# A change to a kernel

A Trainium2 kernel in raw Bass for eight cores. Each change is traced through the code before it is run; then its result is given, and at the end why.

## The inputs

From the reference program:

~~~python
D_MODEL = 1024
BATCH = 4
SEQ = 4096
DEPTH = 4
DEC_BATCH = 8
DEC_SEQ = 32
PAST_LEN = 1024
CHUNK = 64
N_MIXERS = 2
N_SGU_LAYERS = (DEPTH + 1) // 2
N_CONV_LAYERS = DEPTH // 2
SGU_CHUNK = 128
SGU_HEADS = 4
D_SGU_FFN = 6 * D_MODEL
D_SGU = D_SGU_FFN // 2
SGU_HEAD_DIM = D_SGU // SGU_HEADS
CONV_WIDTH = 31
CONV_STATE = CONV_WIDTH - 1
D_FF = -(-8 * D_MODEL // (3 * 256)) * 256
RMS_EPS = 1e-6
LN_EPS = 1e-5
kernel_name = "streaming_gmlp_conformer_conv_hybrid"
def setup_inputs(seed: int = 0) -> dict:
    key = jax.random.key(seed)
    ks = jax.random.split(key, 32)
    f32 = jnp.float32
    def nrm(k, shape, scale):
        return jax.random.normal(k, shape, f32) * scale
    def gain(k, shape):
        return 1.0 + 0.02 * jax.random.normal(k, shape, f32)
    return {
        "x_prompt": nrm(ks[0], (BATCH, SEQ, D_MODEL), 1.0),
        "x_sample": nrm(ks[1], (DEC_BATCH, DEC_SEQ, D_MODEL), 1.0),
        "state_conv": nrm(ks[2], (N_CONV_LAYERS, DEC_BATCH, CONV_STATE, D_MODEL), 0.5),
        "norm_mix_g": gain(ks[3], (DEPTH, D_MODEL)),
        "norm_ffn_g": gain(ks[4], (DEPTH, D_MODEL)),
        "norm_final_g": gain(ks[5], (D_MODEL,)),
        "sgu_w_in": nrm(ks[6], (N_SGU_LAYERS, D_MODEL, D_SGU_FFN), D_MODEL ** -0.5),
        "sgu_b_in": nrm(ks[7], (N_SGU_LAYERS, D_SGU_FFN), 0.02),
        "sgu_ln_g": gain(ks[8], (N_SGU_LAYERS, D_SGU)),
        "sgu_ln_b": nrm(ks[9], (N_SGU_LAYERS, D_SGU), 0.02),
        "sgu_w_s": nrm(ks[10], (N_SGU_LAYERS, SGU_HEADS, SGU_CHUNK, SGU_CHUNK), 0.5 * SGU_CHUNK ** -0.5),
        "sgu_b_s": gain(ks[11], (N_SGU_LAYERS, SGU_HEADS, SGU_CHUNK)),
        "sgu_w_out": nrm(ks[12], (N_SGU_LAYERS, D_SGU, D_MODEL), D_SGU ** -0.5),
        "sgu_b_out": nrm(ks[13], (N_SGU_LAYERS, D_MODEL), 0.02),
        "conv_w_pw1": nrm(ks[14], (N_CONV_LAYERS, D_MODEL, 2 * D_MODEL), D_MODEL ** -0.5),
        "conv_b_pw1": nrm(ks[15], (N_CONV_LAYERS, 2 * D_MODEL), 0.02),
        "conv_w_dw": nrm(ks[16], (N_CONV_LAYERS, CONV_WIDTH, D_MODEL), CONV_WIDTH ** -0.5),
        "conv_b_dw": nrm(ks[17], (N_CONV_LAYERS, D_MODEL), 0.02),
        "conv_ln_g": gain(ks[18], (N_CONV_LAYERS, D_MODEL)),
        "conv_ln_b": nrm(ks[19], (N_CONV_LAYERS, D_MODEL), 0.02),
        "conv_w_pw2": nrm(ks[20], (N_CONV_LAYERS, D_MODEL, D_MODEL), D_MODEL ** -0.5),
        "conv_b_pw2": nrm(ks[21], (N_CONV_LAYERS, D_MODEL), 0.02),
        "ffn_w_gate": nrm(ks[22], (DEPTH, D_MODEL, D_FF), D_MODEL ** -0.5),
        "ffn_w_up": nrm(ks[23], (DEPTH, D_MODEL, D_FF), D_MODEL ** -0.5),
        "ffn_w_down": nrm(ks[24], (DEPTH, D_FF, D_MODEL), D_FF ** -0.5),
    }
~~~

## The kernel

This version passes the check below. Parts that the changes do not touch are left out, as marked.

~~~python
import numpy as np
from contextlib import ExitStack
import concourse.bass as bass
import concourse.mybir as mybir
from concourse.bass_utils import run_bass_kernel_spmd
F32 = mybir.dt.float32
BF16 = mybir.dt.bfloat16
AF = mybir.ActivationFunctionType
ALU = mybir.AluOpType
NCORES = 8
D = 1024
KC = 8
DEPTH = 4
DSGU = 3072
DFF = 2816
ST_COLS = [(0, 1152), (1152, 1088)]
T_ALL = 2240
MAIN1 = 1024
# ... lines 19 to 25 stand in the diff
SLOT = 4096
NSLOT = 3
NUG = 8
PP_LAYOUT = {}
_off = 0
for _name, _n in [("mixg", 32), ("ffng", 32), ("fing", 8), ("binu", 48), ("lng", 48), ("lnb", 48),
                  ("bout", 16), ("bpw1", 32), ("bdwq", 64), ("clng", 16), ("clnb", 16),
# ... lines 33 to 37 left out
    def then_inc(self, sem, n):
        return self
# ... lines 40 to 59 left out
    def wait_ge(self, sem, value):
        if self.raw is not None and self.seen.get(sem.name, 0) < value:
            self.seen[sem.name] = value
            self.raw.wait_ge(sem, value)
# ... lines 64 to 69 left out
    def tick(self, key):
        self.n += self.step
        self.value[key] = self.n
        return self.sem, self.step
    def at(self, key):
        return self.sem, self.value.get(key, 0)
    def last(self):
        return self.sem, self.n
def build_program():
    nc = bass.Bass("TRN2", target_bir_lowering=False)
    def din(name, shape):
        return nc.dram_tensor(name, list(shape), F32, kind="ExternalInput").ap()
    def dout(name, shape):
        return nc.dram_tensor(name, list(shape), F32, kind="ExternalOutput").ap()
# ... lines 84 to 105 left out
    d_in = nc.dram_tensor("glu_by_phase", [KC, 128, 4, max(NT)], BF16, kind="Internal").ap()
    d_out = nc.dram_tensor("conv_by_phase", [KC, 4, 128, max(NO)], F32, kind="Internal").ap()
    with ExitStack() as es:
# ... lines 109 to 112 left out
        BIG = sb("BIG", [128, 30720], BF16)
        AUX = sb("AUX", [128, 15872], BF16)
        RING = sb("RING", [128, NSLOT, SLOT], BF16)
        SQ = sb("SQ", [128, 2, KC, 384], BF16)
        FT = sb("FT", [128, 6, 384], F32)
# ... lines 118 to 126 left out
        TAIL = sb("TAIL", [128, 2, KC * 4, 8], BF16)
        STATS = sb("STATS", [128, 10, 6, 6], F32)
        MV = sb("MV", [128, 10, 2], F32)
        SC = sb("SC", [128, 4, 10], F32)
        EPS = sb("EPS", [128, 2], F32)
        FLAG = sb("FLAG", [128, 1], F32)
        ps = es.enter_context(nc.psum_tensor("ps", [128, 8, 512], F32))
        VS = SQ[:].rearrange("p a k n -> p (a k n)")[:, 0:2 * DSGU].bitcast(F32)
        VN = BIG[:, 0:10 * DSGU].rearrange("p (c n) -> p c n", n=DSGU)
# ... lines 136 to 141 stand in the diff
        SQL = SQ[:].rearrange("p a k n -> p (a k n)")[:, 0:5 * 1120].rearrange("p (c n) -> p c n", n=1120)
        YS = [AUX[:, 0:6144].bitcast(F32).rearrange("p (c n) -> p c n", n=384),
              AUX[:, 6144:12288].bitcast(F32).rearrange("p (c n) -> p c n", n=384),
              BIG[:, 0:6144].bitcast(F32).rearrange("p (c n) -> p c n", n=384)]
        UG = AUX[:, 0:NUG * 1152].rearrange("p (c n) -> p c n", n=1152)
        BV = AUX[:, 9216:9216 + 2 * DSGU].bitcast(F32)
        CB = BV.rearrange("p (c n) -> p c n", n=128)
# ... lines 149 to 157 stand in the diff
        def squares_of(kc):
            return SQL[:, kc] if kc < 5 else SQE[:, kc - 5]
        def pcol(name, idx):
            o = PP_LAYOUT[name] + idx
            return PPS[:, o:o + 1]
        def count(name, step=1):
            return Count(nc, es, name, step)
        c_mm = count("mm_done")
        c_sq = count("squares")
# ... lines 167 to 173 left out
        c_tail = count("tail_copied")
        c_cc = count("conv_evicted")
        c_lna = count("ln_scalars_act")
# ... lines 177 to 181 left out
        c_glu = count("glu")
# ... lines 183 to 188 left out
        c_vs = count("v_sample")
        c_cb = count("mix_bias")
        c_mixf = count("mix_affine")
        c_gated = count("u_gated")
        c_padz = count("pad_zeroed")
        c_flag = count("glu_flagged")
        c_cs = count("conv_bf16")
# ... lines 196 to 201 stand in the diff
        d_y = {(tt, kc): count("d_y%d_%d" % (tt, kc), 16) for tt in range(3) for kc in range(KC)}
        d_ring = [count("d_ring%d" % i, 16) for i in range(NSLOT)]
# ... lines 204 to 210 stand in the diff
        d_bv = [count("d_bv%d" % i, 16) for i in range(6)]
        d_gb = [count("d_gb0", 16), count("d_gb1", 16)]
        d_v = count("d_vout", 16)
# ... lines 214 to 220 stand in the diff
        load_no = {}
        load_parts = {}
        last_group = {}
        def bank(key):
            return group_no[key] % 8
        def tiles_of(st):
            T = ST_COLS[st][1]
# ... lines 228 to 274 left out
        def conv_cols(st, tt):
            first = ([0, 64, 160], [0, 96, 192])[st]
            return first[tt], (first + [NO[st]])[tt + 1] - first[tt]
        def out_parts(st, tt, c0, n):
            nm = whole(st, tt, n)
            parts = [(c0, nm, conv_cols(st, tt)[0])]
# ... lines 281 to 283 left out
        LN_MEAN, LN_RSTD = (0, 1, 4), (2, 3, 5)
# ... lines 285 to 292 left out
        def wait_bank(e, key):
            g = len(group_no)
            group_no[key] = g
            if g - 8 in freed_by:
                e.wait_ge(*freed_by[g - 8])
            return g % 8
# ... lines 299 to 307 left out
        def pe_stats(e, st, site, tiles, tt):
            c0, n = tiles[tt]
            key = ("norm", st, site, tt)
            b = wait_bank(e, key)
            for kc in range(KC):
                e.wait_ge(*c_sq.at((st, site, tt, kc)))
                mm = e.matmul(ps[:, b, 0:n], lhsT=ONES[:, :], rhs=SQ[:, tt % 2, kc, 0:n],
                              start=(kc == 0), stop=(kc == KC - 1))
            mm.then_inc(*c_mm.tick(key))
        def ring_view(s, off, kc, n):
            return RING[:, s or 0, off:off + kc * n].rearrange("p (k n) -> p k n", n=n)
        def pe_sgu(e, st, layer, t_v, tiles):
# ... lines 320 to 322 left out
            for nb in range(6):
                for i, (ci, cc0, rows, tt) in enumerate(chunks):
                    if nb == 0 and i == 2:
                        pe_stats(e, st, site, t_v, 2)
# ... lines 327 to 334 left out
                    mm.then_inc(*c_mm.tick(key))
                    if nb == 1 and i == 0:
                        pe_rowsum(e, st, l)
            for what, idx in SGU_ORDER:
# ... lines 339 to 342 left out
                else:
                    for m, tt in wo_order(idx):
                        if idx == 3 and tt > 0 and m == 3:
                            pe_stats(e, st, ("f", layer), tiles, tt - 1)
                        pe_wo(e, st, l, idx, tiles, m, tt)
        def pe_rowsum(e, st, l):
# ... lines 349 to 354 left out
            mm.then_inc(*c_mm.tick(key))
        def pe_u(e, st, l, dc, tiles):
            for tt, (c0, n) in enumerate(tiles):
# ... lines 358 to 365 left out
                mm.then_inc(*c_mm.tick(key))
        def pe_mix(e, st, l, dc, tiles, chunks):
            hd = dc // 6
            for tt, (c0, n) in enumerate(tiles):
# ... lines 370 to 375 left out
                mm.then_inc(*c_mm.tick(key))
        def pe_wo(e, st, l, hd, tiles, m, tt):
# ... lines 378 to 383 left out
            for kc in range(6):
                dc = hd * 6 + kc
                e.wait_ge(*c_gated.at((st, l, dc, tt)))
                mm = e.matmul(ps[:, b, 0:n], lhsT=w[:, kc, off:off + 128], rhs=UG[:, dc % NUG, c0:c0 + n],
                              start=(kc == 0), stop=(kc == 5))
            mm.then_inc(*c_mm.tick(key))
        def pe_conv(e, st, layer, tiles_c1, tiles):
            l = layer // 2
            site = ("m", layer)
            for m2 in range(4):
                for tt, (c0, n) in enumerate(tiles_c1):
                    for j in range(2):
                        m = m2 * 2 + j
                        if m == 1 and tt == 0:
                            pe_stats(e, st, site, tiles_c1, 2)
                        for half in range(2):
# ... lines 400 to 407 left out
                            mm.then_inc(*c_mm.tick(key))
            for gi in range(32):
                kc, g = gi // 4, gi % 4
                key = ("conv", st, l, gi)
                b = wait_bank(e, key)
                e.wait_ge(*d_xi[kc % 2].at((st, l, kc)))
# ... lines 414 to 436 stand in the diff
            w = ring_view(s, 0, 8, 512)
            off = (m % 4) * 128
            e.wait_ge(*c_hc.at((st, l, kc, tt)))
            mm = e.matmul(ps[:, b, 0:n], lhsT=w[:, kc, off:off + 128], rhs=hA[:, kc, c0:c0 + n],
                          start=(kc == 0), stop=(kc == KC - 1))
            if kc == KC - 1:
                mm.then_inc(*c_mm.tick(key))
        def pe_ln(e, st, l, tt, q, kc, b):
            t0, k = conv_cols(st, tt)
            if q == 0:
                e.wait_ge(*c_cs.at((st, l, kc)))
                src = CB16[st][:, kc]
            else:
                e.wait_ge(*c_sq.at((st, ("ln", l), kc)))
                src = squares_of(kc)[:, 0:4 * NO[st]]
            mm = e.matmul(ps[:, b, 0:4 * k].rearrange("p (q n) -> p q n", q=4), lhsT=ONES[:, :],
                          rhs=src.rearrange("p (q n) -> p q n", q=4)[:, :, t0:t0 + k],
                          start=(kc == 0), stop=(kc == KC - 1))
            if kc == KC - 1:
                mm.then_inc(*c_mm.tick(("ln", st, l, tt, q)))
        def pe_ffn(e, st, layer, tiles):
            site = ("f", layer)
            for mb in range(11):
                for tt, (c0, n) in enumerate(tiles):
                    for j in range(2):
                        if mb == 0 and tt == 0 and j == 1:
                            pe_stats(e, st, site, tiles, 2)
                        for half in range(2):
                            key = ("gu", st, layer, mb * 2 + j, tt, half)
                            b = wait_bank(e, key)
                            s = wait_weights(e, ("wgu", st, layer, mb), key)
# ... lines 468 to 472 left out
                            mm.then_inc(*c_mm.tick(key))
            for m, tt in DOWN_ORDER:
                if m == KC - 1 and tt > 0:
                    pe_stats(e, st, next_site(("f", layer)), tiles, tt - 1)
# ... lines 477 to 481 left out
                for kc in range(22):
                    e.wait_ge(*c_glu.at(("a", st, layer, kc, tt)))
                    mm = e.matmul(ps[:, b, 0:n], lhsT=w[:, kc, :], rhs=A_[:, kc, c0:c0 + n],
                                  start=(kc == 0), stop=(kc == 21))
                mm.then_inc(*c_mm.tick(key))
        def prog_pe(e):
            e.wait_ge(*c_cst.at("ones"))
            for st in range(NST):
                plan, t_final = tiles_of(st)
                pe_stats(e, st, ("m", 0), plan[0][0], 0)
                pe_stats(e, st, ("m", 0), plan[0][0], 1)
# ... lines 493 to 499 left out
                pe_stats(e, st, ("z", DEPTH), t_final, 2)
        def act_square(e, st, site, tiles, tt, kc):
            c0, n = tiles[tt]
            if tt == 2:
                e.wait_ge(*c_mm.at(("norm", st, site, 0)))
            wait_x(e, st, site, kc, tt)
            e.activation(out=SQ[:, tt % 2, kc, 0:n], in_=xA[:, kc, c0:c0 + n],
                         func=AF.Square).then_inc(*c_sq.tick((st, site, tt, kc)))
        def act_rstd(e, st, site, tiles, tt):
            c0, n = tiles[tt]
            key = ("norm", st, site, tt)
            e.wait_ge(*c_mm.at(key))
# ... lines 512 to 514 left out
            e.activation(out=FT[:, tt % 2, 0:n], in_=ps[:, bank(key), 0:n], func=AF.Ln, scale=1.0 / D,
# ... lines 516 to 518 left out
            e.activation(out=FT[:, 2 + tt % 2, 0:n], in_=FT[:, tt % 2, 0:n], func=AF.Exp,
                         scale=-0.5).then_inc(*c_rstd.tick((st, site, tt)))
        def act_norm_by_tile(e, st, site, tiles, first=0, end=3):
# ... lines 522 to 528 left out
        def act_sgu(e, st, layer, t_v, tiles):
# ... lines 530 to 534 left out
            for nb in range(6):
                for i, (ci, cc0, rows, tt) in enumerate(chunks):
# ... lines 537 to 544 left out
                    if nb == 1 and i == 0:
                        rs = ("rs", st, l)
                        e.wait_ge(*c_mm.at(rs))
                        e.wait_ge(*c_wsm.at((st, l, 3)))
                        e.activation(out=RSB, in_=ps[:, bank(rs), :], func=AF.Copy).then_inc(*c_rs.tick(rs))
# ... lines 550 to 557 left out
            for dc in range(24):
                for tt, (c0, n) in enumerate(tiles):
                    key = ("u", st, l, dc, tt)
                    e.wait_ge(*c_mm.at(key))
                    if dc < NUG:
                        e.wait_ge(*c_vg.at(("v", st, l, 5, chunks[-1][0])))
                    else:
                        e.wait_ge(*c_mm.at(("wo", st, l, (dc - NUG) // 6, KC - 1, tt)))
                    e.activation(out=UG[:, dc % NUG, c0:c0 + n], in_=ps[:, bank(key), 0:n], func=AF.Gelu_apprx_tanh,
                                 bias=pcol("binu", l * 24 + dc)).then_inc(*c_ug.tick(key))
                    free_bank(key, c_ug.at(key))
            if st == 1:
                e.wait_ge(*d_v.at(l))
            act_norm_by_tile(e, st, ("f", layer), tiles)
        def act_conv(e, st, layer, tiles_c1, tiles):
# ... lines 573 to 579 stand in the diff
                             func=AF.Copy).then_inc(*c_past.tick(("sample", st, l)))
            for m2 in range(4):
                for tt, (c0, n) in enumerate(tiles_c1):
                    for j in range(2):
                        m = m2 * 2 + j
                        key = ("pw1", st, l, m, tt, 1)
                        e.wait_ge(*c_mm.at(key))
                        e.wait_ge(*c_glu.at(c_gate.n - 1))
# ... lines 588 to 608 stand in the diff
            act_ln_mean(e, st, l, 1)
            act_ln_rstd(e, st, l, 0)
            act_ln_mean(e, st, l, 2)
            act_ln_rstd(e, st, l, 1)
            act_ln_rstd(e, st, l, 2)
            act_silu(e, st, l, tiles, 0)
# ... lines 615 to 618 left out
        def wait_conv_out(e, st, l, kc):
            e.wait_ge(*d_co[kc % 2].at((st, l, kc)))
        def act_conv_square(e, st, l, kc):
            wait_conv_out(e, st, l, kc)
            e.activation(out=squares_of(kc)[:, 0:4 * NO[st]], in_=CC[st][:, kc, :],
                         func=AF.Square).then_inc(*c_sq.tick((st, ("ln", l), kc)))
        def act_ln_mean(e, st, l, tt):
            t0, k = conv_cols(st, tt)
            n = 4 * k
            key = ("ln", st, l, tt, 0)
            mean, rstd = FT[:, LN_MEAN[tt], 0:n], FT[:, LN_RSTD[tt], 0:n]
            e.wait_ge(*c_mm.at(key))
            e.activation(out=mean, in_=ps[:, bank(key), 0:n], func=AF.Copy,
                         scale=1.0 / D).then_inc(*c_lna.tick((st, l, tt, "mean")))
            e.activation(out=rstd, in_=ps[:, bank(key), 0:n], func=AF.Square,
                         scale=1.0 / D).then_inc(*c_lna.tick((st, l, tt, "mean2")))
            free_bank(key, c_lna.at((st, l, tt, "mean2")))
        def act_ln_rstd(e, st, l, tt):
            t0, k = conv_cols(st, tt)
            rstd = FT[:, LN_RSTD[tt], 0:4 * k]
            e.wait_ge(*c_lnd.at((st, l, tt, "var")))
            e.activation(out=rstd, in_=rstd, func=AF.Ln, bias=EPS[:, 1:2]).then_inc(
                *c_lna.tick((st, l, tt, "log")))
            e.wait_ge(*c_lna.at((st, l, tt, "log")))
            e.activation(out=rstd, in_=rstd, func=AF.Exp, scale=-0.5).then_inc(
                *c_lna.tick((st, l, tt, "rstd")))
        def act_silu(e, st, l, tiles, tt):
            c0, n = tiles[tt]
            for kc in range(KC):
                e.wait_ge(*c_lnm.at((st, l, tt, kc)))
                for col, w, t0 in out_parts(st, tt, c0, n):
                    h = e.activation(out=hA[:, kc, col:col + w].rearrange("p (t q) -> p q t", q=4),
                                     in_=CC[st][:, kc, :].rearrange("p (q n) -> p q n", q=4)[:, :, t0:t0 + w // 4],
                                     func=AF.Silu, scale=pcol("clng", l * 8 + kc), bias=pcol("clnb", l * 8 + kc))
                h.then_inc(*c_hc.tick((st, l, kc, tt)))
        def act_ffn(e, st, layer, tiles):
            for mb in range(11):
                for tt, (c0, n) in enumerate(tiles):
                    for j in range(2):
                        key = ("gu", st, layer, mb * 2 + j, tt, 0)
                        e.wait_ge(*c_mm.at(key))
                        e.wait_ge(*c_glu.at(c_gate.n - 1))
                        e.activation(out=FT[:, 4 + c_gate.n % 2, 0:n], in_=ps[:, bank(key), 0:n],
# ... lines 662 to 699 left out
        def dve_h(e, st, site, tiles, tt, kcs):
            kind, layer = site
            c0, n = tiles[tt]
            e.wait_ge(*c_rstd.at((st, site, tt)))
            if kind == "z" and st == 1:
                e.wait_ge(*d_cst[0].at(1))
                e.wait_ge(*d_cst[1].at(1))
            for kc in kcs:
                wait_x(e, st, site, kc, tt)
                e.scalar_tensor_tensor(
                    out=YS[tt][:, kc, 0:n] if kind == "z" else hA[:, kc, c0:c0 + n], in0=xA[:, kc, c0:c0 + n],
                    scalar=pcol(GAIN[kind], (layer % DEPTH) * KC + kc), in1=FT[:, 2 + tt % 2, 0:n],
                    op0=ALU.mult, op1=ALU.mult).then_inc(*c_h.tick((st, site, tt, kc)))
        def dve_sgu_first(e, st, l):
            e.wait_ge(*d_ws.at((st, l)))
            e.wait_ge(*d_const[1].at("mask"))
            if (st, l) != (0, 0):
                e.wait_ge(*c_mm.at(("mix", st if l else 0, 1 - l, 23, 2)))
# ... lines 718 to 720 left out
        def dve_sgu(e, st, layer, t_v, tiles):
# ... lines 722 to 727 left out
            for g, (nb, i, ci, cc0, rows, tt) in enumerate(groups):
# ... lines 729 to 731 left out
                e.wait_ge(*c_mm.at(key))
                e.wait_ge(*d_bv[nb].at((st, l)))
# ... lines 734 to 757 left out
            for hd in range(4):
                for mc in range(6):
                    dc = hd * 6 + mc
                    for tt, (c0, n) in enumerate(tiles):
                        key = ("mix", st, l, dc, tt)
                        par = c_mixf.n % 2
                        e.wait_ge(*c_mm.at(key))
                        e.wait_ge(*c_cb.at((st, l, dc)))
                        if c_gated.n >= 2:
                            e.wait_ge(c_gated.sem, c_gated.n - 1)
                        parts = mix_parts(st, c0, n)
                        for w in (32, 128):
                            at = [p[0] for p in parts if p[4] == w]
                            if at:
                                i0 = parts[0][3] if w == 32 else 0
                                a, k = at[0], len(at)
                                mf = e.scalar_tensor_tensor(
                                    out=FT[:, 4 + par, a:a + k * w].rearrange("p (a i) -> p a i", i=w),
# ... lines 776 to 783 left out
                        e.tensor_tensor(out=UG[:, dc % NUG, c0:c0 + n], in0=FT[:, 4 + par, 0:n],
                                        in1=UG[:, dc % NUG, c0:c0 + n],
                                        op=ALU.mult).then_inc(*c_gated.tick((st, l, dc, tt)))
# ... lines 787 to 790 left out
                for m, tt in wo_order(hd):
                    if hd == 3 and tt > 0 and 3 <= m < 7:
                        dve_h(e, st, ("f", layer), tiles, tt - 1, (2 * m - 6, 2 * m - 5))
                    dve_wo(e, st, layer, tiles, hd, m, tt)
            dve_h(e, st, ("f", layer), tiles, 2, range(KC))
# ... lines 796 to 807 left out
        def dve_cb(e, st, l, hd):
            e.wait_ge(*c_vb.at(("v", st, l, 2 if hd < 2 else 5, 9 if st == 1 else 8)))
            e.wait_ge(*c_rs.at(("rs", st, l)))
            e.wait_ge(*d_bs.at((st, l)))
# ... lines 812 to 815 left out
        def dve_wo(e, st, layer, tiles, hd, m, tt):
# ... lines 817 to 819 left out
            e.wait_ge(*c_mm.at(key))
# ... lines 821 to 840 left out
        def dve_conv(e, st, layer, tiles_c1, tiles):
            l = layer // 2
            glu0 = c_glu.n
            e.wait_ge(*c_mm.at(("dn", st, layer - 1, KC - 1, 2)))
            if st == 0 and l == 1:
                e.memset(GSTA[st][:, :, 0:8], 0.0).then_inc(*c_padz.tick((st, l)))
            for m2 in range(4):
                for tt, (c0, n) in enumerate(tiles_c1):
                    for j in range(2):
# ... lines 850 to 853 left out
                        f = 4 + c_glu.n % 2
                        e.wait_ge(*c_gate.at(("pw1", st, l, m, tt, 1)))
                        e.wait_ge(*c_mm.at(key))
                        t0 = (c0 - 96) // 4 if st == 0 else 8 + c0 // 4
                        last = e.scalar_tensor_tensor(
                            out=GST[st][:, m, :, t0:t0 + nm // 4],
                            in0=ps[:, b, 0:nm].rearrange("p (t r) -> p r t", r=4), scalar=pcol("bpw1", l * 16 + m),
                            in1=FT[:, f, 0:nm].rearrange("p (t r) -> p r t", r=4), op0=ALU.add, op1=ALU.mult)
                        if n > nm:
                            e.scalar_tensor_tensor(
                                out=GST[st][:, m, :, 280:288],
                                in0=ps[:, b, nm:nm + 32].rearrange("p (t r) -> p r t", r=4),
                                scalar=pcol("bpw1", l * 16 + m),
                                in1=FT[:, f, nm:nm + 32].rearrange("p (t r) -> p r t", r=4),
# ... lines 868 to 872 left out
                            e.scalar_tensor_tensor(
                                out=CST[:, m, 0:30], in0=ps[:, b, main_end - 30:main_end],
                                scalar=pcol("bpw1", l * 16 + m), in1=FT[:, f, main_end - 30:main_end],
                                op0=ALU.add, op1=ALU.mult)
                            last = e.scalar_tensor_tensor(
                                out=CST[:, m, 30:62], in0=ps[:, b, nm:nm + 32], scalar=pcol("bpw1", l * 16 + m),
                                in1=FT[:, f, nm:nm + 32], op0=ALU.add, op1=ALU.mult)
                        last.then_inc(*c_glu.tick(c_glu.n + 1))
                        c_glu.value[("pd", st, l, m, tt)] = c_glu.n
                        if n > nm:
                            c_glu.value[("pds", st, l, m)] = c_glu.n
                        free_bank(key, c_glu.at(("pd", st, l, m, tt)))
                        if (st, l, tt) == (0, 0, 0):
                            e.wait_ge(*c_glu.at(("pd", st, l, m, tt)))
# ... lines 887 to 899 stand in the diff
            dve_ln_var(e, st, l, 1)
            dve_ln_sub(e, st, l, 0, range(3, KC))
            dve_ln_var(e, st, l, 2)
            dve_ln_mul(e, st, l, 0, range(KC))
            for m in range(KC):
                dve_ln_sub(e, st, l, 1, (m,))
# ... lines 906 to 918 stand in the diff
            if gi >= NTW:
                e.wait_ge(*c_mm.at(("conv", st, l, gi - NTW)))
            e.tensor_tensor(out=TW[:, gi % NTW].rearrange("p d (c q) -> p d c q", q=4),
                            in0=WTG[:, gi].to_broadcast([128, 9, 32, 4]), in1=SAMEB.to_broadcast([128, 9, 32, 4]),
# ... lines 923 to 930 stand in the diff
            c0, n = tiles[tt]
            key = ("pw2", st, l, m, tt)
            e.wait_ge(*c_mm.at(key))
            e.wait_ge(*c_x.at(("ffn", st, layer - 1, m, tt)))
            e.scalar_tensor_tensor(
                out=xA[:, m, c0:c0 + n], in0=ps[:, bank(key), 0:n], scalar=pcol("bpw2", l * 8 + m),
# ... lines 937 to 939 left out
        def dve_ln_var(e, st, l, tt):
            t0, k = conv_cols(st, tt)
            n = 4 * k
            key = ("ln", st, l, tt, 1)
            var = FT[:, LN_RSTD[tt], 0:n]
            e.wait_ge(*c_mm.at(key))
            e.wait_ge(*c_lna.at((st, l, tt, "mean2")))
            e.scalar_tensor_tensor(out=var, in0=ps[:, bank(key), 0:n], scalar=1.0 / D, in1=var,
                                   op0=ALU.mult, op1=ALU.subtract).then_inc(*c_lnd.tick((st, l, tt, "var")))
            free_bank(key, c_lnd.at((st, l, tt, "var")))
        def dve_ln_sub(e, st, l, tt, kcs):
            t0, k = conv_cols(st, tt)
            mean = FT[:, LN_MEAN[tt], 0:4 * k].rearrange("p (q n) -> p q n", q=4)
            for kc in kcs:
                c = CC[st][:, kc, :].rearrange("p (q n) -> p q n", q=4)[:, :, t0:t0 + k]
                e.wait_ge(*c_sq.at((st, ("ln", l), kc)))
                e.wait_ge(*c_cs.at((st, l, kc)))
                e.wait_ge(*c_lna.at((st, l, tt, "mean")))
                e.tensor_tensor(out=c, in0=c, in1=mean, op=ALU.subtract).then_inc(*c_lns.tick((st, l, tt, kc)))
        def dve_ln_mul(e, st, l, tt, kcs):
            t0, k = conv_cols(st, tt)
# ... lines 961 to 967 stand in the diff
            for mb in range(11):
                for tt, (c0, n) in enumerate(tiles):
                    for j in range(2):
                        mc = mb * 2 + j
                        key = ("gu", st, layer, mc, tt, 1)
                        e.wait_ge(*c_mm.at(key))
                        e.wait_ge(*c_gate.at(("gu", st, layer, mc, tt, 0)))
                        if layer % 2 == 0:
                            e.wait_ge(*c_mm.at(("mix", st, layer // 2, 23, 2)))
                        else:
                            e.wait_ge(*c_hc.at((st, layer // 2, KC - 1, 2)))
                        e.tensor_tensor(out=A_[:, mc, c0:c0 + n], in0=ps[:, bank(key), 0:n],
                                        in1=FT[:, 4 + c_glu.n % 2, 0:n], op=ALU.mult).then_inc(
                                            *c_glu.tick(c_glu.n + 1))
                        c_glu.value[("a", st, layer, mc, tt)] = c_glu.n
                        free_bank(key, c_glu.at(("a", st, layer, mc, tt)))
# ... lines 984 to 986 left out
            for m, tt in DOWN_ORDER:
                if m == KC - 1 and tt > 0:
                    dve_h(e, st, site, tiles, tt - 1, range(4))
                c0, n = tiles[tt]
                key = ("dn", st, layer, m, tt)
                e.wait_ge(*c_mm.at(key))
# ... lines 993 to 996 left out
                if m == KC - 1 and tt > 0:
                    dve_h(e, st, site, tiles, tt - 1, range(4, KC))
            if layer == DEPTH - 1:
                e.wait_ge(*c_mm.at(("dn", st, layer, KC - 1, 2)))
            dve_h(e, st, site, tiles, 2, range(KC))
        def prog_dve(e):
# ... lines 1003 to 1009 left out
            for st in range(NST):
                plan, t_final = tiles_of(st)
                dve_sgu_first(e, st, 0)
                for tt in range(3):
                    dve_h(e, st, ("m", 0), plan[0][0], tt, range(KC))
# ... lines 1015 to 1021 left out
        def ring_load(e, key, parts):
            r = len(load_no)
            load_no[key] = r
            s = r % NSLOT
            if r >= NSLOT:
                before = [k for k, i in load_no.items() if i == r - NSLOT][0]
                e.wait_ge(*c_mm.at(last_group.get(before)))
            off = 0
            for src in parts:
                k, n = src.shape
# ... lines 1032 to 1037 stand in the diff
                    l = layer // 2
                    if layer % 2 == 0:
                        for nb in range(6):
                            ring_load(e, ("wv", st, l, nb), [w_in[l, :, DSGU + nb * 512:DSGU + (nb + 1) * 512]])
                        for what, idx in SGU_ORDER:
                            if what == "u" and idx % 2 == 0:
                                ring_load(e, ("wu", st, l, idx // 2), [w_in[l, :, idx * 128:idx * 128 + 256]])
# ... lines 1045 to 1048 left out
                    else:
                        if st + l > 0:
                            e.wait_ge(*c_tw.at((st if l else 0, 1 - l, 31)))
                        e.dma_start(out=WT[:], in_=wt_d[l]).then_inc(*d_wt.tick((st, l)))
                        for m2 in range(4):
                            ring_load(e, ("wp1", st, l, m2), [w_pw1[l, :, m2 * 256:(m2 + 1) * 256],
                                                              w_pw1[l, :, D + m2 * 256:D + (m2 + 1) * 256]])
# ... lines 1056 to 1061 stand in the diff
                        ring_load(e, ("wd", st, layer, m), [w_down[layer, :, m * 128:(m + 1) * 128]])
        def sp_sgu(e, st, l):
            layer = 2 * l
            first = (st, l) == (0, 0)
            ps_, pl_ = (st, 0) if l else (0, 1)
            if first:
                e.wait_ge(*c_cst.at("same"))
            else:
                e.wait_ge(*c_cb.at((ps_, pl_, 23)))
            e.dma_start(out=WSF[:], in_=wsT_d[l]).then_inc(*d_ws.tick((st, l)))
            e.dma_start(out=BSB[:].rearrange("p h i -> p (h i)"),
                        in_=bs_d[l].partition_broadcast(128)).then_inc(*d_bs.tick((st, l)))
            if not first:
                e.wait_ge(*c_mm.at(("conv", ps_, pl_, 31)))
                e.wait_ge(*c_gated.at((ps_, pl_, 23, 2)))
# ... lines 1077 to 1085 left out
            if st == 1:
# ... lines 1087 to 1092 left out
                        e.dma_start(out=GB[0:32, q, :],
                                    in_=row[l, nb * 512:(nb + 1) * 512].partition_broadcast(32)).then_inc(
                                        *d_gb[q].tick((l, nb)))
                e.wait_ge(*c_vs.at((st, l, 5, 1)))
                e.dma_start(out=vout[l], in_=VS[0:32, :]).then_inc(*d_v.tick(l))
        def sp_bias(e, st, l, nb):
            e.dma_start(out=BV[:, nb * 512:(nb + 1) * 512],
# ... lines 1100 to 1124 stand in the diff
            e.wait_ge(*c_flag.at((st, l, kc, 0)))
            e.wait_ge(*c_padz.at((st, l)))
            e.wait_ge(*c_past.at(("prompt", st, l)))
            e.wait_ge(*c_past.at(("sample", st, l)))
            if st == 1:
                e.wait_ge(*c_glu.at(("pds", st, l, kc)))
            if kc > 0:
                e.wait_ge(*d_gi.at((st, l, kc - 1)))
# ... lines 1133 to 1141 stand in the diff
            e.dma_start(out=PPS[:], in_=pp_d).then_inc(*d_const[0].tick("pp"))
            e.dma_start(out=MASK[:], in_=mask_d).then_inc(*d_const[1].tick("mask"))
            e.dma_start(out=WSF[:, 0, :], in_=same_d).then_inc(*d_const[2].tick("same"))
            e.dma_start(out=FLAG[:], in_=flag_d).then_inc(*d_const[3].tick("flag"))
            e.dma_start(out=PASTF[:], in_=pastT).then_inc(*d_const[4].tick("pastf"))
            for st in range(NST):
                g0, T = ST_COLS[st]
                for tt, (c0, n) in enumerate([(0, 384), (384, 384), (768, T - 768)]):
                    for kc in range(KC):
                        if st == 1:
                            e.wait_ge(*c_h.at((0, ("z", DEPTH), tt, kc)))
                            e.wait_ge(*c_sq.at((0, ("z", DEPTH), tt, kc)))
# ... lines 1154 to 1166 left out
            for c in list(d_y.values()) + d_cst + [d_v]:
# ... lines 1168 to 1286 left out
~~~

## The check

Each version is built for the chip and then run in the instruction-level simulator with its race detector on. The run must end, and the outputs must be finite and agree with the reference within bounds. A version can fail by a data race, a semaphore race, a deadlock, NaN or inf, wrong values, a read of memory that it has not written, or a refusal by the build. The simulator fills memory that was never written with NaN and refuses most reads of bytes that still belong to an earlier tile.

## Change 1, to the kernel above

~~~diff
--- before.py
+++ after.py
@@ -19,7 +19,7 @@
 OWN = [(0, 2080), (2080, 4096)]
 NT = [264, 288]
 NO = [256, 280]
-NTW = 7
+NTW = 9
 NST = 2
 RMS_EPS = 1e-6
 LN_EPS = 1e-5
@@ -136,6 +136,7 @@
         A_ = BIG[:, 0:22 * 1152].rearrange("p (c n) -> p c n", n=1152)
         GST = [BIG[:, 0:KC * 4 * n].rearrange("p (c r n) -> p c r n", c=KC, r=4) for n in NT]
         GSTA = [BIG[:, 0:KC * 4 * n].rearrange("p (c n) -> p c n", n=n) for n in NT]
+        XT = [BIG[:, 0:KC * 4 * n].rearrange("p (c g n) -> p c g n", c=KC, g=4) for n in NT]
         CB16 = [BIG[:, 0:KC * 4 * NT[i]].rearrange("p (c n) -> p c n", c=KC)[:, :, 0:4 * NO[i]] for i in range(2)]
         CC = [BIG[:, 9216:9216 + 2 * KC * 4 * n].bitcast(F32).rearrange("p (c n) -> p c n", c=KC) for n in NO]
         SQE = BIG[:, 27136:27136 + 3 * 1120].rearrange("p (c n) -> p c n", n=1120)
@@ -149,9 +150,8 @@
         VT = AUX[:, 0:3 * 1024].bitcast(F32).rearrange("p (c n) -> p c n", n=512)
         GB = FT[:, 0:3, :].rearrange("p a n -> p (a n)")[:, 0:1024].rearrange("p (c n) -> p c n", n=512)
         RSB = WSF[:].rearrange("p h i -> p (h i)")
-        XT = AUX[:, 0:2304].rearrange("p (b g n) -> p b g n", b=2, g=4)
-        CO = AUX[:, 2304:6784].bitcast(F32).rearrange("p (b g n) -> p b g n", b=2, g=4)
-        TW = AUX[:, 6784:6784 + NTW * 1152].rearrange("p (b d m) -> p b d m", b=NTW, d=9)
+        CO = AUX[:, 0:4480].bitcast(F32).rearrange("p (b g n) -> p b g n", b=2, g=4)
+        TW = AUX[:, 4480:4480 + NTW * 1152].rearrange("p (b d m) -> p b d m", b=NTW, d=9)
         CST = AUX[:, 14880:14880 + 2 * KC * 62].bitcast(F32).rearrange("p (c n) -> p c n", n=62)
         WTG = WT[:].rearrange("p (g d x q) -> p g d x q", g=32, d=9, x=1)
         SAMEB = SAME[:].rearrange("p (x c q) -> p x c q", x=1, q=4)
@@ -196,6 +196,7 @@
         c_tw = count("conv_weights")
         c_lnd = count("ln_scalars_dve")
         c_lns = count("ln_sub")
+        c_lnp = count("ln_sub_pool")
         c_lnm = count("ln_mul")
         d_const = [count("d_const%d" % i, 16) for i in range(5)]
         d_x = {(tt, kc): count("d_x%d_%d" % (tt, kc), 16) for tt in range(3) for kc in range(KC)}
@@ -204,7 +205,7 @@
         d_wt = count("d_wt", 16)
         d_xi = [count("d_xi%d" % i, 16) for i in range(2)]
         d_gi = count("d_glu_out", 16)
-        d_cw = count("d_conv_out", 16)
+        d_cw = [count("d_conv_out%d" % i, 16) for i in range(2)]
         d_co = [count("d_co%d" % i, 16) for i in range(2)]
         d_ws = count("d_ws", 16)
         d_bs = count("d_bs", 16)
@@ -214,7 +215,7 @@
         d_cst = [count("d_cst0", 16), count("d_cst1", 16)]
         every = [c_mm, c_sq, c_ln, c_rstd, c_vg, c_ug, c_rs, c_gate, c_past, c_tail, c_cc, c_lna,
                  c_hc, c_cst, c_wsm, c_vb, c_vln, c_vrs, c_h, c_glu, c_x, c_vst, c_vsc, c_vn, c_vs, c_cb, c_mixf,
-                 c_gated, c_padz, c_flag, c_cs, c_tw, c_lnd, c_lns, c_lnm, d_ws, d_bs, d_v, d_wt, d_gi, d_cw] + d_bv + d_xi + d_co \
+                 c_gated, c_padz, c_flag, c_cs, c_tw, c_lnd, c_lns, c_lnp, c_lnm, d_ws, d_bs, d_v, d_wt, d_gi] + d_cw + d_bv + d_xi + d_co \
             + d_const + d_ring + d_gb + d_cst + list(d_x.values()) + list(d_y.values())
         group_no = {}
         freed_by = {}
@@ -414,23 +415,26 @@
                 e.wait_ge(*c_tw.at((st, l, gi)))
                 for d in range(9):
                     mm = e.matmul(ps[:, b, 0:NO[st]], lhsT=TW[:, gi % NTW, d, :],
-                                  rhs=XT[:, kc % 2, g, d:d + NO[st]], start=(d == 0), stop=(d == 8))
+                                  rhs=XT[st][:, kc, g, d:d + NO[st]], start=(d == 0), stop=(d == 8))
                 mm.then_inc(*c_mm.tick(key))
             ln_banks = {(tt, q): wait_bank(e, ("ln", st, l, tt, q)) for tt in range(3) for q in range(2)}
-            for tt in range(3):
-                for q in range(2):
-                    for kc in range(KC - 1):
+            for kc in range(KC):
+                for tt in range(3):
+                    for q in range(2):
                         pe_ln(e, st, l, tt, q, kc, ln_banks[tt, q])
-            for tt in range(3):
-                for q in range(2):
-                    pe_ln(e, st, l, tt, q, KC - 1, ln_banks[tt, q])
             for tt, (c0, n) in enumerate(tiles):
-                banks = [wait_bank(e, ("pw2", st, l, m, tt)) for m in range(KC)]
-                for kc in range(KC):
-                    for m in range(KC):
-                        pe_pw2(e, st, l, m, tt, kc, banks[m], c0, n)
-                if tt > 0:
-                    pe_stats(e, st, ("f", layer), tiles, tt - 1)
+                if tt == 0:
+                    banks = [wait_bank(e, ("pw2", st, l, m, 0)) for m in range(KC)]
+                    for kc in range(KC):
+                        for m in range(KC):
+                            pe_pw2(e, st, l, m, tt, kc, banks[m], c0, n)
+                    continue
+                for m in range(KC):
+                    if m == 6:
+                        pe_stats(e, st, ("f", layer), tiles, tt - 1)
+                    b = wait_bank(e, ("pw2", st, l, m, tt))
+                    for kc in range(KC):
+                        pe_pw2(e, st, l, m, tt, kc, b, c0, n)
         def pe_pw2(e, st, l, m, tt, kc, b, c0, n):
             key = ("pw2", st, l, m, tt)
             s = wait_weights(e, ("wp2", st, l, m // 4), key)
@@ -573,7 +577,7 @@
             l = layer // 2
             e.wait_ge(*c_mm.at(("dn", st, layer - 1, KC - 1, 2)))
             if st == 1:
-                e.wait_ge(*c_tail.at((0, l)))
+                e.wait_ge(*c_tail.at((0, l, KC - 1)))
                 e.activation(out=GSTA[st][:, :, 0:8], in_=TAIL[:, l, :, :],
                              func=AF.Copy).then_inc(*c_past.tick(("prompt", st, l)))
                 e.activation(out=GSTA[st][:, :, 272:280], in_=PASTF[:, l, :, :],
@@ -588,21 +592,17 @@
                         e.activation(out=FT[:, 4 + c_gate.n % 2, 0:n], in_=ps[:, bank(key), 0:n], func=AF.Sigmoid,
                                      bias=pcol("bpw1", l * 16 + 8 + m)).then_inc(*c_gate.tick(key))
                         free_bank(key, c_gate.at(key))
-            if st == 0:
-                for m in range(KC):
-                    e.wait_ge(*c_glu.at(("pd", st, l, m, 2)))
-                e.activation(out=TAIL[:, l, :, :], in_=GSTA[st][:, :, 256:264],
-                             func=AF.Copy).then_inc(*c_tail.tick((st, l)))
             for gi in range(32):
                 key = ("conv", st, l, gi)
                 e.wait_ge(*c_mm.at(key))
                 if gi >= 8:
-                    e.wait_ge(*d_cw.at((st, l, gi // 4 - 2)))
+                    e.wait_ge(*d_cw[gi // 4 % 2].at((st, l, gi // 4 - 2)))
                 e.activation(out=CO[:, gi // 4 % 2, gi % 4, 0:NO[st]], in_=ps[:, bank(key), 0:NO[st]], func=AF.Identity,
                              bias=pcol("bdwq", l * 32 + gi)).then_inc(*c_cc.tick((st, l, gi)))
                 free_bank(key, c_cc.at((st, l, gi)))
-                if gi % 4 == 2 and gi >= 6:
-                    act_conv_square(e, st, l, gi // 4 - 1)
+                if gi % 4 == 3 and gi >= 11:
+                    act_conv_square(e, st, l, gi // 4 - 2)
+            act_conv_square(e, st, l, KC - 2)
             e.activation(out=SC[:, 1, 0:1], in_=EPS[:, 1:2], func=AF.Ln)
             act_conv_square(e, st, l, KC - 1)
             act_ln_mean(e, st, l, 0)
@@ -887,13 +887,18 @@
                             e.tensor_scalar(out=GST[st][:, m, :, 0:8], in0=GST[st][:, m, :, 0:8],
                                             scalar1=FLAG[:, 0:1], scalar2=None, op0=ALU.mult).then_inc(
                                                 *c_flag.tick((st, l, m, tt)))
+                        if st == 0 and tt == 2:
+                            e.wait_ge(*c_glu.at(("pd", st, l, m, tt)))
+                            e.tensor_copy(out=TAIL[:, l, 4 * m:4 * m + 4, :],
+                                          in_=GST[st][:, m, :, 256:264]).then_inc(*c_tail.tick((st, l, m)))
                         if c_glu.n - glu0 <= NTW:
                             dve_conv_weights(e, st, l, c_glu.n - glu0 - 1)
             for gi in range(32):
                 if gi + NTW < 32:
                     dve_conv_weights(e, st, l, gi + NTW)
-                if gi % 4 == 2 and gi >= 6:
-                    dve_conv_copy(e, st, l, gi // 4 - 1)
+                if gi % 4 == 3 and gi >= 11:
+                    dve_conv_copy(e, st, l, gi // 4 - 2)
+            dve_conv_copy(e, st, l, KC - 2)
             dve_conv_copy(e, st, l, KC - 1)
             dve_ln_var(e, st, l, 0)
             dve_ln_sub(e, st, l, 0, range(3))
@@ -906,13 +911,11 @@
                 dve_ln_mul(e, st, l, 1, (m,))
             for m in range(KC):
                 dve_pw2(e, st, layer, tiles, m, 0)
-                dve_ln_sub(e, st, l, 2, (m,))
-                dve_ln_mul(e, st, l, 2, (m,))
+            dve_ln_mul(e, st, l, 2, range(KC))
             for tt in (1, 2):
                 for m in range(KC):
-                    if 3 <= m < 7:
-                        dve_h(e, st, ("f", layer), tiles, tt - 1, (2 * m - 6, 2 * m - 5))
                     dve_pw2(e, st, layer, tiles, m, tt)
+                dve_h(e, st, ("f", layer), tiles, tt - 1, range(KC))
             dve_h(e, st, ("f", layer), tiles, 2, range(KC))
         def dve_conv_weights(e, st, l, gi):
             e.wait_ge(*d_wt.at((st, l)))
@@ -923,8 +926,7 @@
                             op=ALU.mult).then_inc(*c_tw.tick((st, l, gi)))
         def dve_conv_copy(e, st, l, kc):
             wait_conv_out(e, st, l, kc)
-            e.wait_ge(*d_xi[kc % 2].at((st, l, kc)))
-            e.wait_ge(*c_tail.at((st, l)))
+            e.wait_ge(*c_mm.at(("conv", st, l, 4 * kc + 3)))
             e.tensor_copy(out=CB16[st][:, kc], in_=CC[st][:, kc, :]).then_inc(*c_cs.tick((st, l, kc)))
         def dve_pw2(e, st, layer, tiles, m, tt):
             l = layer // 2
@@ -961,7 +963,10 @@
             rstd = FT[:, LN_RSTD[tt], 0:4 * k].rearrange("p (q n) -> p q n", q=4)
             for kc in kcs:
                 c = CC[st][:, kc, :].rearrange("p (q n) -> p q n", q=4)[:, :, t0:t0 + k]
-                e.wait_ge(*c_lns.at((st, l, tt, kc)))
+                if tt < 2:
+                    e.wait_ge(*c_lns.at((st, l, tt, kc)))
+                else:
+                    e.wait_ge(*c_lnp.at((st, l, kc)))
                 e.wait_ge(*c_lna.at((st, l, tt, "rstd")))
                 e.tensor_tensor(out=c, in0=c, in1=rstd, op=ALU.mult).then_inc(*c_lnm.tick((st, l, tt, kc)))
         def dve_ffn(e, st, layer, tiles):
@@ -1032,6 +1037,15 @@
                 e.dma_start(out=ring_view(s, off, k // 128, n),
                             in_=src.rearrange("(k p) n -> p k n", p=128)).then_inc(*d_ring[s].tick(key))
                 off += k // 128 * n
+        def pool_ln_sub(e, st, l):
+            t0, k = conv_cols(st, 2)
+            mean = FT[:, LN_MEAN[2], 0:4 * k].rearrange("p (q n) -> p q n", q=4)
+            for kc in range(KC):
+                c = CC[st][:, kc, :].rearrange("p (q n) -> p q n", q=4)[:, :, t0:t0 + k]
+                e.wait_ge(*c_sq.at((st, ("ln", l), kc)))
+                e.wait_ge(*c_cs.at((st, l, kc)))
+                e.wait_ge(*c_lna.at((st, l, 2, "mean")))
+                e.tensor_tensor(out=c, in0=c, in1=mean, op=ALU.subtract).then_inc(*c_lnp.tick((st, l, kc)))
         def prog_pool(e):
             for st in range(NST):
                 for layer in range(DEPTH):
@@ -1056,6 +1070,8 @@
                         for s in range(2):
                             ring_load(e, ("wp2", st, l, s), [w_pw2[l, :, s * 512:(s + 1) * 512]])
                     for mb in range(11):
+                        if layer % 2 == 1 and mb == 1:
+                            pool_ln_sub(e, st, l)
                         ring_load(e, ("wgu", st, layer, mb), [w_gate[layer, :, mb * 256:(mb + 1) * 256],
                                                               w_up[layer, :, mb * 256:(mb + 1) * 256]])
                     for m in range(KC):
@@ -1100,25 +1116,30 @@
                         in_=binv_d[l, nb * 512:(nb + 1) * 512].partition_broadcast(128)).then_inc(
                             *d_bv[nb].tick((st, l)))
         def sp_conv_out(e, st, l):
-            for kc in range(2):
+            for kc in range(4):
                 sp_glu(e, st, l, kc)
                 sp_conv_in(e, st, l, kc)
             if st == 1:
                 e.wait_ge(*c_glu.at(("pd", st, l, KC - 1, 2)))
                 e.dma_start(out=convT[:, l, 0, :, :], in_=CST[:, :, 0:30]).then_inc(*d_cst[0].tick(l))
                 e.dma_start(out=convT[:, l, 1, :, :], in_=CST[:, :, 32:62]).then_inc(*d_cst[1].tick(l))
-            for kc in range(2, KC):
+            for kc in range(4, KC):
                 sp_glu(e, st, l, kc)
+                sp_conv_in(e, st, l, kc)
             for kc in range(KC):
-                if kc + 2 < KC:
-                    sp_conv_in(e, st, l, kc + 2)
                 e.wait_ge(*c_cc.at((st, l, 4 * kc + 3)))
                 e.dma_start(out=d_out[kc, :, :, 0:NO[st]].rearrange("g p n -> p g n"),
-                            in_=CO[:, kc % 2, :, 0:NO[st]]).then_inc(*d_cw.tick((st, l, kc)))
-                e.wait_ge(*d_cw.at((st, l, kc)))
-                e.dma_start(out=CC[st][:, kc, :].rearrange("p (q n) -> p q n", q=4),
-                            in_=d_out[kc, :, :, 0:NO[st]].rearrange("g (c q) n -> (g c) q n", q=4)).then_inc(
-                                *d_co[kc % 2].tick((st, l, kc)))
+                            in_=CO[:, kc % 2, :, 0:NO[st]]).then_inc(*d_cw[kc % 2].tick((st, l, kc)))
+                if kc > 0:
+                    sp_conv_back(e, st, l, kc - 1)
+            sp_conv_back(e, st, l, KC - 1)
+        def sp_conv_back(e, st, l, kc):
+            e.wait_ge(*d_cw[kc % 2].at((st, l, kc)))
+            if kc >= 2:
+                e.wait_ge(*d_co[kc % 2].at((st, l, kc - 2)))
+            e.dma_start(out=CC[st][:, kc, :].rearrange("p (q n) -> p q n", q=4),
+                        in_=d_out[kc, :, :, 0:NO[st]].rearrange("g (c q) n -> (g c) q n", q=4)).then_inc(
+                            *d_co[kc % 2].tick((st, l, kc)))
         def sp_glu(e, st, l, kc):
             for tt in range(3):
                 e.wait_ge(*c_glu.at(("pd", st, l, kc, tt)))
@@ -1133,9 +1154,10 @@
             e.dma_start(out=d_in[kc, :, :, 0:NT[st]], in_=GST[st][:, kc, :, :]).then_inc(*d_gi.tick((st, l, kc)))
         def sp_conv_in(e, st, l, kc):
             e.wait_ge(*d_gi.at((st, l, kc)))
+            e.wait_ge(*c_tail.at((st, l, kc)))
             if kc >= 2:
-                e.wait_ge(*c_mm.at(("conv", st, l, 4 * kc - 5)))
-            e.dma_start(out=XT[:, kc % 2, :, 0:NT[st]],
+                e.wait_ge(*d_xi[kc % 2].at((st, l, kc - 2)))
+            e.dma_start(out=XT[st][:, kc, :, :],
                         in_=d_in[kc, :, :, 0:NT[st]].rearrange("(g c) r n -> (c r) g n", g=4)).then_inc(
                             *d_xi[kc % 2].tick((st, l, kc)))
         def prog_sp(e):
~~~

### Trace

1. Hunks in order.
 - `NTW` goes from 7 to 9.
 - `XT` becomes a per-`st` view of BIG, [128, 8, 4, NT].
 - `CO` moves to AUX 0:4480 and `TW` to AUX 4480 onward, with 9 slots.
 - Semaphore `c_lnp` is new; `d_cw` becomes a pair; `every` follows.
 - PE: conv rhs reads `XT[st][:, kc, g, ...]`; the `pe_ln` loop puts kc outermost; pw2 tiles 1 and 2 go bank by bank, with `pe_stats` at m == 6.
 - ACT: TAIL copy removed; its `c_tail` key is now (0, l, 7); squares lag two kc.
 - DVE: TAIL copy per m; CB16 copy lags two kc and waits on conv matmuls; tile 2 subtraction goes to Pool; `dve_h` follows each pw2 tile.
 - Pool: `pool_ln_sub` before `wgu` mb 1.
 - SP: inputs for all kc come first; `sp_conv_back` is split out; waits change in `sp_conv_in`.

2. AUX layout. CO holds 2*4*280 fp32, which is 4480 bf16 columns. TW ends at 4480 + 9*1152 = 14848, the same end as 6784 + 7*1152, below CST at 14880. The lower part of TW covers UG columns. DVE starts the layer with `e.wait_ge(*c_mm.at(("dn", st, layer - 1, KC - 1, 2)))`, and every wo matmul reading UG precedes that dn on PE. That closes the layout.

3. Does the next SGU layer write AUX 0:4480 while a CO read is in flight? The DMA for kc 6 or 7 out of CO signals `d_cw`; `sp_conv_back` waits on it before issuing the CC load; DVE waits on `d_co` in `dve_conv_copy` and ACT in `act_conv_square`. Both engines that write there later are therefore behind the CO reads.

4. TW slots. In the pw1 loop `c_glu.n - glu0 <= NTW` gives gi 0..8. Then gi+9 runs 9..31, and each waits on conv gi-9. gi=9 reuses slot 0 after conv 0; gi=31 reuses slot 4 after conv 22. No gap and no duplicate.

5. XT over GST. For each kc both occupy exactly columns kc*4*n to (kc+1)*4*n of BIG. Writers and readers of GST kc before the XT DMA are the glu writes (three `pd` waits in `sp_glu`), padding and past (`c_padz`, `c_past`, `c_flag`), the sample part (`pds`), the DMA to `d_in`, and the TAIL copy. `sp_conv_in` waits `d_gi.at((st, l, kc))` and `c_tail.at((st, l, kc))`. For st = 1 no such `c_tail` key is ticked, so the value is 0, and no copy of GST into TAIL exists there. The DMA shape [128, 4, NT] matches the source, and rhs columns d:d+NO end at 8+NO = NT (264, 288).

6. Next use of those bytes: CB16 kc starts at the same column. `dve_conv_copy` waits conv 4*kc+3, the last matmul on XT kc, and `d_co` for its source. CC starts at 9216, and GST ends at 8448 or 9216. No overlap.

7. Could ACT at st = 1 read TAIL too early? DVE ticks `c_tail` 1..8 for l = 0 and 9..16 for l = 1; ACT waits for m = 7. The copy out `TAIL[:, l, 4m:4m+4, :]` equals rows c*4+r of the old GSTA slice, and it waits on `c_glu` `pd` of tt 2 first, so the same-engine read after write that the Trainium skill's Vector engine page warns of is covered.

8. DMA semaphores. The skill's DMA page warns that two DMAs in flight on one semaphore can meet each other's wait.
 - `d_xi[kc % 2]`: kc=2 is issued after the wait for kc=0, and kc=7 after kc=5.
 - `d_cw`: at trip kc=2, back(0) has already waited `d_cw[0]`; at kc=7, back(5) has waited `d_cw[1]`.
 - `d_co`: `sp_conv_back(kc)` waits kc-2.
 - `d_gi` stays one in flight.
 Across layers, consumers of the last counts precede the next glu values that SP waits for.

9. Squares and copies. gi = 11, 15, 19, 23, 27, 31 give kc 0..5, then KC-2 and KC-1: all eight, once. Cycle? At gi=11 ACT waits for back(0), which needs CO writes up to gi 7 only. At gi=31, back(5) needs trip kc=6 on SP, hence gi 27. ACT's own CO writes wait for kc-2 on the matching parity. DVE at gi=11 has already built weights through 20, and its wait needs only gi 7. SP's input section no longer depends on PE. No cycle.

10. `pe_ln`. Six accumulations are open together, each in its own bank from six consecutive `wait_bank` calls, so `start` at kc 0 clears no neighbour. The final ticks at kc 7 come in order tt, q. ACT and DVE consume tile 0 onward as before.

11. Pool subtraction. Operands are SBUF fp32 CC and FT[4]; no PSUM, which GpSimd cannot access. Waits are `c_sq`, `c_cs` and the tile 2 mean. DVE `dve_ln_mul` for tt 2 waits `c_lnp`, ACT silu waits `c_lnm`, and the FFN gates on ACT that reuse FT[4] come after. Consecutive Pool trips touch different kc, so the GPSIMD page's warning about cross-core reads does not apply.

12. Can Pool's place deadlock? Three ring slots: `wgu` 0 reuses the slot of `wp1` 3, so it waits for pw1 only. `wgu` 1 reuses `wp2` 0, freed only at pw2 tile 2; the subtraction stands before it. Its inputs need conv and LN work only. Closed.

13. Banks in pw2. Tile 0 takes eight. Tile 1: m0..m5 reuse tile 0 banks, S0 reuses m6, m6 reuses m7, m7 reuses tile 1 m0. Tile 2: m0..m4 follow tile 1 m1..m5, m5 needs S0 freed by ACT rstd, S1 needs tile 1 m6. DVE evicts all of tile 0, waits Pool in `dve_ln_mul`, evicts tile 1, then `dve_h` tile 0 waits rstd of S0. S0 needs squares of tile 0, hence tile 0 evictions only. ACT lines 522 to 528 and 615 to 618 are left out. The old DVE order needed rstd 0 midway through tile 1, stricter than now, so an ACT order that served it serves this one.

14. hA. `dve_h` of tile tt-1 overwrites hA columns read by pw2 of that tile; DVE has already waited on all eight of those matmuls in `dve_pw2`. FT[0] and FT[2] were last read by LN tile 0, behind silu 0 on ACT. SQ is rewritten by ACT after var 2, which follows every `pe_ln` read.

15. DRAM `d_in` and `d_out` are rewritten a layer later, behind PE, ACT and DVE waits on the earlier reads. Semaphores grow by two to about 113, under the 256 on the core, of which some are reserved.

16. No fault is established. The riskiest new access is the XT DMA over GST bytes, closed by `d_gi` and `c_tail` in `sp_conv_in`, and CB16 over XT, closed by the conv 4*kc+3 wait. The remaining doubt lies in the left-out ACT lines. The forecast is a pass.

Verdict before the run: it passes the check (chance of passing: 88 in 100).

### Result

The version passed the check. It also gave the right result on a Trainium2 chip.

## Why change 1 passed

A near version deadlocked:

~~~text
DeadlockException: Deadlock detected!
simulate(): machine quiescent with 5 timeline(s) still parked — deadlock:
  Core 0: SP waits for ACT, ACT waits for SP.
  Core 0: SP is stuck at I-42201 (EventSemaphore, just before kernel.py:1129): conv_evicted (Sem110) is 7 and must be >= 8. ACT I-29231 (Activation, kernel.py:600) would add 1, but comes 3 instructions after I-29228, where ACT is stuck; 120 more instructions would add to it.
  Core 0: ACT is stuck at I-29228 (EventSemaphore, just before kernel.py:622): d_co0 (Sem198) is 0 and must be >= 16. SP I-42204 (DMACopy, kernel.py:1138) would add 16, but comes 3 instructions after I-42201, where SP is stuck; 15 more instructions would add to it.
[cut]
~~~

From that version to this one:

~~~diff
--- before.py
+++ after.py
@@ -601,6 +601,7 @@
                              bias=pcol("bdwq", l * 32 + gi)).then_inc(*c_cc.tick((st, l, gi)))
                 free_bank(key, c_cc.at((st, l, gi)))
-                if gi % 4 == 2 and gi >= 6:
-                    act_conv_square(e, st, l, gi // 4 - 1)
+                if gi % 4 == 3 and gi >= 11:
+                    act_conv_square(e, st, l, gi // 4 - 2)
+            act_conv_square(e, st, l, KC - 2)
             e.activation(out=SC[:, 1, 0:1], in_=EPS[:, 1:2], func=AF.Ln)
             act_conv_square(e, st, l, KC - 1)
@@ -896,6 +897,7 @@
                 if gi + NTW < 32:
                     dve_conv_weights(e, st, l, gi + NTW)
-                if gi % 4 == 2 and gi >= 6:
-                    dve_conv_copy(e, st, l, gi // 4 - 1)
+                if gi % 4 == 3 and gi >= 11:
+                    dve_conv_copy(e, st, l, gi // 4 - 2)
+            dve_conv_copy(e, st, l, KC - 2)
             dve_conv_copy(e, st, l, KC - 1)
             dve_ln_var(e, st, l, 0)
~~~

The riskiest spot is the loop between ACT and SP around `CO`. On SP, `sp_conv_back(e, st, l, kc - 1)` runs only after the wait on `c_cc.at((st, l, 4 * kc + 3))` of the next kc, so the return of kc 0 needs evictions 0 to 7. The change therefore also delays the reader: `if gi % 4 == 3 and gi >= 11:` squares `gi // 4 - 2`, so kc 0 is requested after twelve evictions and kc 5 after all 32, while kc 5 needs 28. The squares of 6 and 7 follow the loop.

The near version kept `if gi % 4 == 2 and gi >= 6:` with `gi // 4 - 1`. After gi = 6 ACT has made seven evictions and waits in `act_conv_square` for kc 0. The message shows this: `conv_evicted` is 7 and SP needs 8; ACT is stuck at I-29228 on `d_co0`, which SP's I-42204 would raise; the eighth eviction, I-29231, stands behind ACT's wait. The code gives the rule: ACT, which evicts, may wait for a returned kc only after issuing every eviction that SP demands before that return.

DVE's earlier copy is not in the printed cycle. By the code its weights at gi = 6 already reach 15, so it likely would not have blocked this alone (not run).

The trace in hindsight. Step 9 decided it: it found that "back(0), which needs CO writes up to gi 7 only" is asked for at gi = 11, and checked the end with back(5) needing gi 27. The gi 7 is the bound that the near version broke by asking for kc 0 at gi = 6. One sentence of step 9 is too wide: "SP's input section no longer depends on PE" holds for the conv matmuls only, since `sp_glu` still waits on `c_glu`, which DVE raises after the pw1 matmuls; the verdict is not affected. Recounted: 14848 as the end of `TW`, slot 4 for gi = 31, the bank chain of step 13 and 113 semaphores. Step 13 leaned on the ACT lines left out, as step 16 said; the pass settles that they close no cycle in the simulator, and the separate chip run gave the right result.

To carry over. When a queue's return transfer is put behind the next item's wait, count how many evictions that wait needs, and check that the evicting engine has issued them all before it waits for the return, at the first and last trips.
